# A change to a kernel

A Trainium2 kernel in Tile. Each change is traced through the code before it is run; then its result is given, and at the end why.

## The inputs

From the reference program:

~~~python
D_MODEL = 1024
BATCH = 1
SEQ = 256
DEPTH = 1
MEM_LEN = 256
MEM_HEADS = 4
MEM_HEAD_DIM = D_MODEL // MEM_HEADS
A_HEADS = 8
A_HEAD_DIM = 64
A_WIDTH = A_HEADS * A_HEAD_DIM
MOBA_BLOCK = 256
MOBA_TOPK = 3
B_HEADS = 4
B_QK_DIM = 64
B_V_DIM = 2 * B_QK_DIM
B_QK_WIDTH = B_HEADS * 2 * B_QK_DIM
B_WIDTH = B_HEADS * B_V_DIM
MIX_WIDTH = A_WIDTH + B_WIDTH
IN_WIDTH = 3 * A_WIDTH + 2 * B_QK_WIDTH + B_WIDTH
IN_SPLITS = [A_WIDTH, 2 * A_WIDTH, 3 * A_WIDTH, 3 * A_WIDTH + B_QK_WIDTH, 3 * A_WIDTH + 2 * B_QK_WIDTH]
N_ATT_HEADS = A_HEADS + B_HEADS
REL_BUCKETS = 32
REL_MAX_DIST = 128
D_FF = -(-8 * D_MODEL // (3 * 256)) * 256
Q_BLOCK = 128
EPS = 1e-6
NEG_INF = -1e30
kernel_name = "hybrid_moba_diffattn_parallel_heads"
_drawn_inputs = setup_inputs
def setup_inputs(seed: int = 0) -> dict:
    key = jax.random.key(seed)
    ks = jax.random.split(key, 24)
    f32 = jnp.float32
    def w(k, shape, fan_in):
        return jax.random.normal(k, shape, f32) * (fan_in ** -0.5)
    def gain(k, shape):
        return 1.0 + 0.02 * jax.random.normal(k, shape, f32)
    return {
        "x": jax.random.normal(ks[0], (BATCH, SEQ, D_MODEL), f32),
        "mem": jax.random.normal(ks[1], (BATCH, MEM_LEN, D_MODEL), f32),
        "mix_norm_g": gain(ks[2], (DEPTH, D_MODEL)),
        "w_in": w(ks[3], (DEPTH, D_MODEL, IN_WIDTH), D_MODEL),
        "moba_out_g": gain(ks[4], (DEPTH, A_WIDTH)),
        "diff_lambda": 0.1 * jax.random.normal(ks[5], (DEPTH, 4, B_QK_DIM), f32),
        "diff_subln_g": gain(ks[6], (DEPTH, B_V_DIM)),
        "w_out": w(ks[7], (DEPTH, MIX_WIDTH, D_MODEL), MIX_WIDTH),
        "rel_bias_table": 0.5 * jax.random.normal(ks[8], (REL_BUCKETS, N_ATT_HEADS), f32),
        "cross_norm_g": gain(ks[9], (DEPTH, D_MODEL)),
        "mem_norm_g": gain(ks[10], (DEPTH, D_MODEL)),
        "w_cq": w(ks[11], (DEPTH, D_MODEL, MEM_HEADS * MEM_HEAD_DIM), D_MODEL),
        "w_ck": w(ks[12], (DEPTH, D_MODEL, MEM_HEADS * MEM_HEAD_DIM), D_MODEL),
        "w_cv": w(ks[13], (DEPTH, D_MODEL, MEM_HEADS * MEM_HEAD_DIM), D_MODEL),
        "w_co": w(ks[14], (DEPTH, MEM_HEADS * MEM_HEAD_DIM, D_MODEL), MEM_HEADS * MEM_HEAD_DIM),
        "ffn_norm_g": gain(ks[15], (DEPTH, D_MODEL)),
        "w_gate": w(ks[16], (DEPTH, D_MODEL, D_FF), D_MODEL),
        "w_up": w(ks[17], (DEPTH, D_MODEL, D_FF), D_MODEL),
        "w_down": w(ks[18], (DEPTH, D_FF, D_MODEL), D_FF),
        "final_norm_g": gain(ks[19], (D_MODEL,)),
    }
def setup_inputs(seed=0):
    import zlib
    import numpy as np
    out = dict(_drawn_inputs(seed))
    spreads = {}
    factors = {'moba_out_g': 5.146,
     'diff_subln_g': 5.799,
     'cross_norm_g': 8.0,
     'mem_norm_g': 8.0,
     'ffn_norm_g': 4.955,
     'final_norm_g': 2.853}
    for name, (base, spread) in spreads.items():
        noise = np.random.default_rng([zlib.crc32(name.encode()), seed]).standard_normal(out[name].shape)
        drawn = base * np.exp(spread * noise) if base else spread * noise
        out[name] = __import__('jax').numpy.asarray(drawn.astype(out[name].dtype))
    for name, factor in factors.items():
        out[name] = (out[name] * factor).astype(out[name].dtype)
    return out
~~~

## The kernel

This version passes the check below. Parts that the changes do not touch are left out, as marked.

~~~python
import math
from contextlib import ExitStack
import numpy as np
import concourse.bass as bass
import concourse.tile as tile
from concourse import mybir
from concourse.masks import make_identity
from concourse._compat import with_exitstack
FT = mybir.dt.float32
FR = mybir.dt.float32r
AF = mybir.ActivationFunctionType
OP = mybir.AluOpType
AX = mybir.AxisListType
P = 128
D = 1024
S = 256
KT = D // P
FF = 2816
NFF = FF // P
EPS = 1e-6
NWARM = 6
RATE = 0.625
NEG = -1e30
LAMBDA_INIT = 0.8 - 0.6 * math.exp(0.0)
def rel_buckets():
    n = np.arange(S)
    big = np.maximum(n, 16).astype(np.float32) / np.float32(16)
    large = 16 + (np.log(big) / np.float32(math.log(128 / 16)) * np.float32(16)).astype(np.int32)
    return np.where(n < 16, n, np.minimum(large, 31))
@with_exitstack
def layer(ctx: ExitStack, tc: tile.TileContext, x, mem, mix_norm_g, w_in, moba_out_g, diff_lambda,
          diff_subln_g, w_out, rel_bias_table, cross_norm_g, mem_norm_g, w_cq, w_ck, w_cv, w_co,
          ffn_norm_g, w_gate, w_up, w_down, final_norm_g, out):
    nc = tc.nc
    ctx.enter_context(tc.manual_schedule())
    const = ctx.enter_context(tc.tile_pool(name="const", bufs=1))
    slots = ctx.enter_context(tc.tile_pool(name="slots", bufs=1))
    wpool = ctx.enter_context(tc.tile_pool(name="wpool", bufs=3))
    small = ctx.enter_context(tc.tile_pool(name="small", bufs=3))
    dram = ctx.enter_context(tc.tile_pool(name="dram", bufs=1, space=bass.MemoryType.DRAM))
    ps = ctx.enter_context(tc.tile_pool(name="ps", bufs=1, space=bass.MemoryType.PSUM))
    def slot(i, dt=FR):
        return slots.tile([P, KT, S], dt, name=f"b{i}", tag=f"b{i}")
    def acc(name="acc"):
        return ps.tile([P, 2, 256], FT, name=name, tag="acc", bufs=3)
    def att(name="att"):
        return ps.tile([P, 2, 256], FT, name=name, tag="att", bufs=3)
    def obank(name="ob"):
        return ps.tile([P, 512], FT, name=name, tag="ob", bufs=2)
    chunks = []
    def cols(w, c):
        return w[0, :, c * 256:(c + 1) * 256].rearrange("(k p) c -> p k c", p=P), (KT, 256)
    def rows(w, r, c, nk, nc_):
        return (w[0, r * P:(r + nk) * P, c * nc_:(c + 1) * nc_].rearrange("(k p) c -> p k c", p=P),
                (nk, nc_))
    for base in (0, 6):
        qk = [cols(w_in, base + i) for i in range(4)]
        chunks += [qk[0], qk[2], qk[1], qk[3]]
        v0 = 2 if base == 0 else 5
        chunks += [rows(w_in, 0, v0, 4, 512), rows(w_in, 4, v0, 4, 512)]
    chunks += [cols(w_ck, i) for i in range(4)]
# ... lines 62 to 69 left out
    NP = 4
    raws, ready = {}, {}
    state = {"dma": 0, "part": 0, "use": 0, "done": 0, "slot": 0, "credit": 0.0, "pool": ()}
    def wdma(parts=1):
        i = state["dma"]
        if i >= len(chunks):
            return
        state["dma"] = i + 1
        src, (a, b) = chunks[i]
        t = wpool.tile([P, a, b], FT, name="wr", tag="wr")
        n = a // parts
        for q in range(parts):
            nc.sync.dma_start(t[:, q * n:(q + 1) * n, :], src[:, q * n:(q + 1) * n, :])
        raws[i] = t
    held = []
    def wflush():
        while held:
            eng, l, t, h = held.pop()
            eng.tensor_tensor(l, t, h, op=OP.subtract)
    def wpart():
# ... lines 90 to 95 left out
        if q == 0:
            ready[i] = (wpool.tile([P, a, b], FR, name="wh", tag="wh"),
                        wpool.tile([P, a, b], FR, name="wl", tag="wl"))
# ... lines 99 to 102 left out
        held.append((nc.gpsimd if q in state["pool"] else nc.vector, l, t, h))
# ... lines 104 to 106 left out
    todo = {}
    def at(slot, fn, *args):
        todo.setdefault(max(slot, state["slot"] + 1), []).append((fn, args))
    def later(n, fn, *args):
        at(state["slot"] + n, fn, *args)
    def tick():
        state["slot"] += 1
        for fn, args in todo.pop(state["slot"], ()):
            fn(*args)
        use = state["use"]
        lead = state["part"] - NP * use
        state["credit"] += 0.5 if lead >= 6 or state["slot"] < 24 else 0.5625
        while state["credit"] >= 1.0:
            state["credit"] -= 1.0
            if state["part"] < NP * (state["done"] + 3):
                wpart()
    def wuse():
        i = state["use"]
        state["use"] = i + 1
        if i:
            while state["part"] < NP * (i + 1):
                wpart()
            if state["part"] == NP * (i + 1):
                wflush()
        return ready[i]
    def run(steps, done=True):
        for n, (fn, args) in enumerate(steps):
            fn(*args)
            if done and n == len(steps) - 1:
                state["done"] += 1
            tick()
    tT = const.tile([12, 32], FT, name="tT")
    nc.gpsimd.dma_start(tT, rel_bias_table.rearrange("b h -> h b"))
    gvA = const.tile([8, P], FT, name="gvA")
# ... lines 141 to 147 left out
    w0 = wpool.tile([P, wa_, wb_], FT, name="wr", tag="wr")
# ... lines 149 to 155 left out
    wdma()
    memn = slot(3, FT)
    warm = const.tile([P, 1], FT, name="warm")
    nc.vector.memset(warm, 0.0)
    nc.scalar.activation(warm, warm, AF.Exp)
    still = const.tile([P, 512], mybir.dt.bfloat16, name="still")
    nc.vector.memset(still, 0.0)
    clock = obank("clock")
    for _ in range(NWARM):
        nc.tensor.matmul(clock, still[:, 0:P], still, start=True, stop=True)
    ident = const.tile([P, P], FT, name="ident")
    make_identity(nc, ident)
    ones = const.tile([P, P], FT, name="ones")
    nc.gpsimd.memset(ones, 1.0)
    mhalf = const.tile([P, 8], FT, name="mhalf")
    nc.gpsimd.memset(mhalf, -0.5)
    gvB = const.tile([29, P], FT, name="gvB")
# ... lines 173 to 177 left out
    lp = const.tile([P, 4, 64], FT, name="lp")
    nc.sync.dma_start(lp.rearrange("p a b -> p (a b)"),
                        bass.AP(tensor=diff_lambda.tensor, offset=diff_lambda.offset,
                                ap=[[0, P], [1, 256]]))
    mixer = ExitStack()
    mx = mixer.enter_context(tc.tile_pool(name="mixer", bufs=1))
    strip = mx.tile([12, 384], FT, name="strip")
    bias = mx.tile([P, 12, 256], FT, name="bias")
# ... lines 186 to 193 left out
    strip_d = dram.tile([nr, 12, 384], FT, name="strip_d")
    nc.sync.dma_start(strip_d.rearrange("r h c -> h r c"), strip[:, None, :].to_broadcast([12, nr, 384]))
    sd = strip_d[:, :, :]
    def bias_load(h0, n):
        for q in range(P // nr):
            nc.sync.dma_start(bias[q * nr:(q + 1) * nr, h0:h0 + n, :], bass.AP(
                tensor=sd.tensor, offset=sd.offset + 127 - q * nr + 384 * h0,
                ap=[[12 * 384 - 1, nr], [384, n], [1, 256]]))
    sq = const.tile([P, D], FT, name="sq")
    gT = const.tile([P, 37], FT, name="gT")
    G_MIX, G_CROSS, G_MEM, G_FFN, G_MOBA, G_SUB = 0, 8, 16, 24, 32, 36
    def g(i):
        return gT[:, i:i + 1]
    def load_g(gv, r, n):
        gp = obank("gp")
        nc.tensor.transpose(gp[:, 0:n], gv, ident[:n, :n])
        nc.vector.tensor_copy(gT[:, r:r + n], gp[:, 0:n])
    def load_g_rest():
        load_g(gvB, 8, 29)
        nc.vector.tensor_scalar(gT[:, 36:37], gT[:, 36:37], 1.0 - LAMBDA_INIT, None, op0=OP.mult)
    def rstd(ssum, n, width, name):
        t = small.tile([P, n], FT, name=name + "v", tag=f"rv{n}")
        nc.vector.tensor_scalar(t, ssum, 1.0 / width, EPS, op0=OP.mult, op1=OP.add)
        r = const.tile([P, n], FT, name=name)
        nc.gpsimd.tensor_tensor(r, t, mhalf[:, :n], op=OP.pow)
        return r
    def row_bcast(r2, name):
        pr = obank("pr").rearrange("p (a b) -> p a b", a=2)
        for t in range(2):
            nc.tensor.transpose(pr[:, 0, t * P:(t + 1) * P], r2[:, t:t + 1].to_broadcast([P, P]), ident)
        R = const.tile([P, 1, 256], FT, name=name)
        nc.scalar.activation(R[:, 0, :], pr[:, 0, :], AF.Copy)
        return R
    def transposed(src, j, bank):
        for a in range(2):
            for t in range(2):
                nc.tensor.transpose(bank[:, a, t * P:(t + 1) * P],
                                    src[:, t, (2 * j + a) * P:(2 * j + a + 1) * P], ident)
    def split_g(dH, dL, j, srcs, gi):
        for k, a in ((2 * j, 0), (2 * j + 1, 1)):
            nc.scalar.activation(dH[:, k, :], srcs[:, a, :], AF.Copy, scale=g(gi + k))
        for k, a in ((2 * j, 0), (2 * j + 1, 1)):
            nc.vector.scalar_tensor_tensor(dL[:, k, :], srcs[:, a, :], g(gi + k), dH[:, k, :],
                                           op0=OP.mult, op1=OP.subtract)
    def split(dH, dL, src):
        nc.scalar.activation(dH, src, AF.Copy)
        nc.vector.tensor_tensor(dL, src, dH, op=OP.subtract)
    def ws(o, w, a, k, first, last):
        (h, l), (aH, aL) = w, a
        for c in range(2):
            cs = slice(c * P, (c + 1) * P)
            for q, (m, b) in enumerate(((h, aH), (h, aL), (l, aH))):
                nc.tensor.matmul(o[:, c, :], m[:, k, cs], b[:, k, :], start=first and c == 0 and q == 0,
                                 stop=last and q == 2, skip_group_check=True)
    def ws_steps(o, w, a, kts=range(KT)):
        return [(ws, (o, w, a, k, k == 0, k == KT - 1)) for k in kts]
    def as_(o, a, ka, ts, w, kw, cs, start, stop):
        (aH, aL), (h, l) = a, w
        for q, (m, b) in enumerate(((aH, h), (aL, h), (aH, l))):
            nc.tensor.matmul(o, m[:, ka, ts], b[:, kw, cs], start=start and q == 0,
                             stop=stop and q == 2, skip_group_check=True)
    def flat(t):
        return t.rearrange("p a b -> p (a b)")
    xT = const.tile([P, KT, S], FT, name="xT")
    hH, hL = slot(1), slot(2)
    h = (hH, hL)
    def x_t(j):
        b = att("xb") if j < 3 else obank("xb").rearrange("p (a b) -> p a b", a=2)
        transposed(xv, j, b)
        xs = xT[:, 2 * j:2 * j + 2, :]
        if j == 0:
            split_g(hH, hL, j, b, G_MIX)
            at(3, nc.vector.tensor_copy, xs, b)
            return
        if j % 2:
            nc.scalar.activation(xs, b, AF.Copy)
        else:
            nc.vector.tensor_copy(xs, b)
        split_g(hH, hL, j, xs, G_MIX)
    RX = {}
    def x_stats():
        ss = const.tile([P, 2], FT, name="ssx")
        for t in range(2):
            nc.scalar.activation(sq, xv[:, t, :], AF.Square, accum_out=ss[:, t:t + 1])
        RX[1] = rstd(ss, 2, D, "rx")
    def x_row():
        RX[0] = row_bcast(RX[1], "RX")
    lam = const.tile([P, 1], FT, name="lam")
    nlam = const.tile([P, 1], FT, name="nlam")
    def load_lambda():
        ls = const.tile([P, 4], FT, name="ls")
        for i in range(2):
            nc.vector.scalar_tensor_tensor(sq[:, :64], lp[:, 2 * i, :], 1.0, lp[:, 2 * i + 1, :], op0=OP.mult,
                                           op1=OP.mult, accum_out=ls[:, i:i + 1])
        nc.scalar.activation(ls[:, 2:4], ls[:, 0:2], AF.Exp)
        nc.vector.tensor_sub(lam, ls[:, 2:3], ls[:, 3:4])
        nc.vector.tensor_scalar(nlam, lam, LAMBDA_INIT, -1.0, op0=OP.add, op1=OP.mult)
    QK = {}
    KS = slot(0).rearrange("p a b -> p (a b)").rearrange("p (n c h s) -> p n c h s", n=2, c=2, h=2)
    def half(r):
        return slice(64 * r, 64 * r + 64)
    def qk_evac(o, name, is_q):
        d = mx.tile([P, 2, 256], FT, name=name, tag="q" if is_q else "k", bufs=2)
        R = RX[0].to_broadcast([P, 2, 256])
        if is_q:
            nc.vector.scalar_tensor_tensor(d, o, 0.125, R, op0=OP.mult, op1=OP.mult)
            later(1, q_high, name, d)
        else:
            nc.vector.tensor_tensor(d, o, R, op=OP.mult)
            later(1, k_high, name, d)
    def q_high(name, d):
        qs = mx.tile([P, 2, 2, P], FR, name="qs", tag="qs", bufs=2)
        for r in range(2):
            for to in (half(r), half(1 - r)):
                nc.scalar.activation(qs[to, :, r, :], d[half(r), :, P:], AF.Copy)
        later(1, q_low, name, d, qs)
    def q_low(name, d, qs):
        ql = mx.tile([P, 2, P], FR, name="ql", tag="ql", bufs=2)
        for r in range(2):
            nc.vector.tensor_tensor(ql[half(r)], d[half(r), :, P:], qs[half(r), :, r, :], op=OP.subtract)
        QK[name] = d, qs, ql
    def k_high(name, d):
        ks = KS[:, int(name[-1])]
        for r in range(2):
            nc.scalar.activation(ks[half(r), :, r, :], d[half(r)], AF.Copy)
        later(1, k_low, name, d, ks)
    def k_low(name, d, ks):
        for r in range(2):
            nc.vector.tensor_tensor(ks[half(1 - r), :, r, :], d[half(r)], ks[half(r), :, r, :], op=OP.subtract)
        QK[name] = d, ks
    def qk_chunk(name, is_q, delay=1):
        w = wuse()
        o = acc()
        run(ws_steps(o, w, h))
        later(delay, qk_evac, o, name, is_q)
    V = slot(7, FT).rearrange("p a b -> p (a b)").rearrange("p (m t c) -> p m t c", m=2, t=2)
    def as_chunks(a):
        os_ = [acc(), acc()]
        for k4 in range(2):
            w = wuse()
            run([(as_, (flat(os_[t]), a, 4 * k4 + k, slice(t * P, (t + 1) * P), w, k, slice(0, 512),
                        k4 == 0 and k == 0, k4 == 1 and k == 3)) for k in range(4) for t in range(2)])
        return os_
    def v_chunk(m):
        os_ = as_chunks(h)
        for t in range(2):
            nc.scalar.activation(V[:, m, t, :], flat(os_[t]), AF.Copy, scale=RX[1][:, t:t + 1])
    lsum = const.tile([P, 16, 2], FT, name="lsum")
    rl = const.tile([P, 16, 2], FT, name="rl")
    E, PT = {}, {}
    def logits(i, bh, q, k, c, r):
        (qT, qs, ql), (kT, ks) = QK[q], QK[k]
        rs = half(r)
        b = flat(att())
        nc.tensor.matmul(b[:, 0:P], qT[rs, c, 0:P], kT[rs, c, 0:P], start=True, stop=True)
        nc.tensor.matmul(b[:, P:3 * P], qs[:, c, r, :], ks[:, c, r, :], start=True, stop=False)
        nc.tensor.matmul(b[:, P:3 * P], ql[rs, c, :], ks[rs, c, r, :], start=False, stop=True)
        e = mx.tile([P, 384], FT, name="e", tag="e", bufs=5)
        nm = small.tile([P, 2], FT, name="nm", tag="nm", bufs=4)
        for t in range(2):
            cs = slice(t * P, t * P + (t + 1) * P)
            nc.vector.tensor_tensor_reduce(out=e[:, cs], in0=b[:, cs], in1=bias[:, bh, (1 - t) * P:256],
                                           op0=OP.add, op1=OP.min, scale=-1.0, scalar=3e38,
                                           accum_out=nm[:, t:t + 1])
        E[i] = e
        later(1, numer, i, e, nm)
    def numer(i, e, nm):
        for t in range(2):
            cs = slice(t * P, t * P + (t + 1) * P)
            nc.scalar.activation(e[:, cs], e[:, cs], AF.Exp, bias=nm[:, t:t + 1], scale=-1.0,
                                 accum_out=lsum[:, i, t:t + 1])
    def p_t(i):
        e = E.pop(i)
        b = flat(att())
        for q in range(3):
            nc.tensor.transpose(b[:, q * P:(q + 1) * P], e[:, q * P:(q + 1) * P], ident)
        PT[i] = mx.tile([P, 384], FT, name="pt", tag="pt", bufs=8)
        nc.scalar.activation(PT[i], b[:, 0:384], AF.Copy)
    def pv(i, m, key, w):
        pt, v, o = PT.pop(i), V[:, m], O[key]
        hd = i if key == "a" else (i - 8) // 2
        cs = slice(hd * w, hd * w + w)
        nc.tensor.matmul(o[0][:, cs], pt[:, 0:P], v[:, 0, cs], start=True, stop=True)
        nc.tensor.matmul(o[1][:, cs], pt[:, P:2 * P], v[:, 0, cs], start=True, stop=False)
        nc.tensor.matmul(o[1][:, cs], pt[:, 2 * P:3 * P], v[:, 1, cs], start=False, stop=True)
    def diff_mix(hd):
        i0, i1 = 8 + 2 * hd, 9 + 2 * hd
        e0, e1 = E[i0], E.pop(i1)
        c = rl[:, i1, :]
        nc.vector.reciprocal(rl[:, i0:i1 + 1, :], lsum[:, i0:i1 + 1, :])
        nc.vector.scalar_tensor_tensor(c, c, nlam, lsum[:, i0, :], op0=OP.mult, op1=OP.mult)
        for t in range(2):
            cs = slice(t * P, t * P + (t + 1) * P)
            nc.vector.scalar_tensor_tensor(e0[:, cs], e1[:, cs], c[:, t:t + 1], e0[:, cs],
                                           op0=OP.mult, op1=OP.add)
    on = slot(6, FT).rearrange("p a b -> p (a b)").rearrange("p (m t c) -> p m t c", m=2, t=2)
    O = {}
    ssa = const.tile([P, 2], FT, name="ssa")
    def moba_norm(t):
        if t == 0:
            nc.vector.reciprocal(rl[:, 0:8, :], lsum[:, 0:8, :])
        nc.vector.tensor_tensor(on[:, 0, t, :].rearrange("p (h d) -> p h d", d=64),
                                O["a"][t].rearrange("p (h d) -> p h d", d=64),
                                rl[:, 0:8, t:t + 1].to_broadcast([P, 8, 64]), op=OP.mult)
        later(1, lambda: nc.scalar.activation(sq[:, :512], on[:, 0, t, :], AF.Square, accum_out=ssa[:, t:t + 1]))
    def moba_rstd():
        O["ra"] = rstd(ssa, 2, 512, "ra")
    def moba_scale():
        for t in range(2):
            nc.vector.tensor_scalar(on[:, 0, t, :], on[:, 0, t, :], O["ra"][:, t:t + 1], None, op0=OP.mult)
    ssb = const.tile([P, 2, 4], FT, name="ssb")
    rd = const.tile([P, 2, 4], FT, name="rd")
    def diff_stats(t):
        for hd in range(4):
            nc.scalar.activation(sq[:, :P], O["b"][t][:, hd * P:(hd + 1) * P], AF.Square,
                                 accum_out=ssb[:, t, hd:hd + 1])
    def diff_rstd():
        for t in range(2):
            nc.vector.tensor_copy(rd[:, t, :], rl[:, 8:16:2, t])
        nc.vector.tensor_tensor(ssb, ssb, rd, op=OP.mult)
        nc.vector.tensor_tensor(ssb, ssb, rd, op=OP.mult)
        O["rb"] = rstd(ssb.rearrange("p a b -> p (a b)"), 8, P, "rb")
    def diff_scale():
        nc.vector.tensor_tensor(rd.rearrange("p a b -> p (a b)"), rd.rearrange("p a b -> p (a b)"), O["rb"],
                                op=OP.mult)
        for t in range(2):
            nc.vector.tensor_tensor(on[:, 1, t, :].rearrange("p (h d) -> p h d", d=P),
                                    O["b"][t].rearrange("p (h d) -> p h d", d=P),
                                    rd[:, t, :, None].to_broadcast([P, 4, P]), op=OP.mult)
    M = {}
    def mix_t(e2):
        if "mix" not in M:
            M["mix"] = (slot(1), slot(2))
        mixH, mixL = M["mix"]
        bank = att()
        for a in range(2):
            e = 2 * e2 + a
            for t in range(2):
                nc.tensor.transpose(bank[:, a, t * P:(t + 1) * P],
                                    on[:, e // 4, t, (e % 4) * P:(e % 4 + 1) * P], ident)
        for a in range(2):
            e = 2 * e2 + a
            gi = g(G_MOBA + e) if e < 4 else g(G_SUB)
            nc.scalar.activation(mixH[:, e, :], bank[:, a, :], AF.Copy, scale=gi)
        for a in range(2):
            e = 2 * e2 + a
            gi = g(G_MOBA + e) if e < 4 else g(G_SUB)
            nc.vector.scalar_tensor_tensor(mixL[:, e, :], bank[:, a, :], gi, mixH[:, e, :],
                                           op0=OP.mult, op1=OP.subtract)
    memv = flat(memn).rearrange("p (t c) -> p t c", t=2)
    def mem_load():
        nc.sync.dma_start(memv, mem[0].rearrange("(t p) c -> p t c", p=P))
    ssm = const.tile([P, 2], FT, name="ssm")
    def mem_stats(t):
        nc.scalar.activation(sq, memv[:, t, :], AF.Square, accum_out=ssm[:, t:t + 1])
    def mem_rstd():
        M["r"] = rstd(ssm, 2, D, "rm")
    def mem_scale(t):
        nc.vector.tensor_scalar(memv[:, t, :], memv[:, t, :], M["r"][:, t:t + 1], None, op0=OP.mult)
    m = (slot(4), slot(5))
    def mem_t(j):
        bank = att()
        transposed(memv, j, bank)
        split_g(*m, j, bank, G_MEM)
    at(9, x_stats)
    at(20, x_row)
    at(13, load_g_rest)
# ... lines 461 to 465 left out
    for i in range(8):
        at(28 + 4 * i, logits, i, i, f"qa{i // 4}", f"ka{i // 4}", i // 2 % 2, i % 2)
        at(34 + 4 * i, p_t, i)
        at((51, 52, 53, 54, 56, 59, 63, 67)[i], pv, i, 0, "a", 64)
    for t in range(2):
# ... lines 471 to 474 left out
    def heads(key):
        O[key] = [obank("oh"), obank("oh")]
    at(50, heads, "a")
    at(98, moba_norm, 0)
# ... lines 479 to 486 left out
    at(102, heads, "b")
    for hd in range(4):
        at((76, 80, 93, 97)[hd], diff_mix, hd)
        at((80, 84, 97, 101)[hd], p_t, 8 + 2 * hd)
        at((104, 105, 106, 107)[hd], pv, 8 + 2 * hd, 1, "b", P)
    for t in range(2):
        at(110 + t, diff_stats, t)
# ... lines 494 to 501 left out
    x_t(1)
    state["pool"] = (2, 3)
    for _ in range(3):
        wpart()
        wflush()
    for _ in range(NWARM // 2):
        nc.tensor.matmul(clock, still[:, 0:P], still, start=True, stop=True)
    state["credit"] = -3.0
    def pool_share(*q):
        state["pool"] = q
    at(1, x_t, 2)
    at(2, x_t, 3)
    at(2, pool_share)
    qk_chunk("qa0", True, 13)
    qk_chunk("ka0", False, 6)
    qk_chunk("qa1", True)
    qk_chunk("ka1", False)
    v_chunk(0)
    qk_chunk("qb0", True)
    qk_chunk("kb0", False)
    qk_chunk("qb1", True)
    qk_chunk("kb1", False)
    v_chunk(1)
    KH, KL = slot(0), slot(3)
    for c in range(4):
        w = wuse()
        o = acc()
        run(ws_steps(o, w, m))
        split(KH[:, 2 * c:2 * c + 2, :], KL[:, 2 * c:2 * c + 2, :], o)
    mixer.close()
    late = ctx.enter_context(tc.tile_pool(name="late", bufs=1))
    cross = ExitStack()
    cx = cross.enter_context(tc.tile_pool(name="cross", bufs=1))
    def cross_ops():
        return tuple(cx.tile([P, KT, S], FR, name="c" + n, tag="c" + n) for n in "HL")
    gfin = late.tile([P, D], FT, name="gfin")
    at(400, lambda: nc.gpsimd.dma_start(gfin, bass.AP(
        tensor=final_norm_g.tensor, offset=final_norm_g.offset, ap=[[0, P], [1, D]])))
    VH, VL = (flat(slot(i)).rearrange("p (t c) -> p t c", t=2) for i in (6, 7))
    def mem_v(c):
        os_ = as_chunks(m)
        for t in range(2):
            split(VH[:, t, c * 512:(c + 1) * 512], VL[:, t, c * 512:(c + 1) * 512], flat(os_[t]))
    mem_v(0)
    def pair(a, evac, by_k=False, late_kts=(6, 7)):
        w0, w1 = wuse(), wuse()
        o = [acc(), acc()]
        early = [k for k in range(KT) if k not in late_kts]
        if by_k:
            run([st for k in early for i, w in enumerate((w0, w1)) for st in ws_steps(o[i], w, a, [k])],
                done=False)
        else:
            for i, w in enumerate((w0, w1)):
                run(ws_steps(o[i], w, a, early), done=False)
        for i, w in enumerate((w0, w1)):
            run(ws_steps(o[i], w, a, late_kts))
            evac(i, o[i])
    def single(a, evac, i):
        w = wuse()
        o = acc()
        run(ws_steps(o, w, a))
        evac(i, o)
    def residual(sqacc, dH, dL, gi):
        def evac(i, o):
            xs = xT[:, 2 * i:2 * i + 2, :]
            nc.vector.tensor_tensor(xs, o, xs, op=OP.add)
            split_g(dH, dL, i, xs, gi)
            if i == 0:
                nc.scalar.activation(sqacc, xs, AF.Square)
                return
            s2 = late.tile([P, 2, 256], FT, name="s2", tag="s2", bufs=2)
            nc.scalar.activation(s2, xs, AF.Square)
            nc.vector.tensor_tensor(sqacc, sqacc, s2, op=OP.add)
            if i == 3:
                nc.vector.tensor_tensor(sqacc[:, 0, :], sqacc[:, 0, :], sqacc[:, 1, :], op=OP.add)
        return evac
    def token_rstd(sqacc, name):
        b = att()
        for t in range(2):
            nc.tensor.matmul(b[:, 0, 2 * t:2 * t + 2], sqacc[:, 0, t * P:(t + 1) * P], ones[:, 0:2],
                             start=True, stop=True)
        c = small.tile([P, 2], FT, name="tr", tag="tr", bufs=2)
        nc.vector.tensor_copy(c, b[:, 0, 0:4:2])
        return rstd(c, 2, D, name)
    h2 = cross_ops()
    sqa = const.tile([P, 2, 256], FT, name="sqa")
    ev = residual(sqa, *h2, G_CROSS)
    for i in range(4):
        single(M["mix"], ev, i)
    q2 = (slot(1), slot(2))
    def q_evac(i, o):
        split(q2[0][:, 2 * i:2 * i + 2, :], q2[1][:, 2 * i:2 * i + 2, :], o)
    r1s = const.tile([P, 2], FT, name="r1s")
    def cross_rstd():
        r1 = token_rstd(sqa, "r1")
        nc.vector.tensor_scalar(r1s, r1, 1.0 / 16.0, None, op0=OP.mult)
    lc = const.tile([P, 4, 2], FT, name="lc")
    PC, PS = {}, {}
    def cross_logits(hd):
        b = att()
        for t in range(2):
            n = 0
            for kt in (2 * hd, 2 * hd + 1):
                for a, k in ((q2[0], KH), (q2[1], KH), (q2[0], KL)):
                    nc.tensor.matmul(b[:, t, :], a[:, kt, t * P:(t + 1) * P], k[:, kt, :],
                                     start=n == 0, stop=n == 5)
                    n += 1
        nm = small.tile([P, 2], FT, name="nmc", tag="nmc", bufs=4)
        nc.vector.tensor_reduce(nm, b, axis=AX.X, op=OP.max, negate=True)
        nc.vector.tensor_tensor(nm, nm, r1s, op=OP.mult)
        later(1, cross_numer, hd, b, nm)
    def cross_numer(hd, b, nm):
        e = cx.tile([P, 2, 256], FT, name="ec", tag="ec", bufs=3)
        for t in range(2):
            nc.scalar.activation(e[:, t, :], b[:, t, :], AF.Exp, bias=nm[:, t:t + 1],
                                 scale=r1s[:, t:t + 1], accum_out=lc[:, hd, t:t + 1])
        later(1, cross_norm, hd, e)
    def cross_norm(hd, e):
        rc = small.tile([P, 2], FT, name="rc", tag="rc", bufs=4)
        nc.vector.reciprocal(rc, lc[:, hd, :])
        for t in range(2):
            nc.vector.tensor_scalar(e[:, t, :], e[:, t, :], rc[:, t:t + 1], None, op0=OP.mult)
        PC[hd] = e
    def cross_t(hd):
        e = PC.pop(hd)
        b = att()
        for mt in range(2):
            for t in range(2):
                nc.tensor.transpose(b[:, mt, t * P:(t + 1) * P], e[:, t, mt * P:(mt + 1) * P], ident)
        PS[hd] = (cx.tile([P, 2, 256], FR, name="pH", tag="pH", bufs=3),
                  cx.tile([P, 2, 256], FR, name="pL", tag="pL", bufs=3))
        split(*PS[hd], b)
    oT = []
    def cross_pv(hd):
        if not oT:
            oT.extend(cross_ops())
        pH, pL = PS.pop(hd)
        o = obank("oc").rearrange("p (a b) -> p a b", a=2)
        for dv in range(2):
            cs = slice(hd * 256 + dv * P, hd * 256 + (dv + 1) * P)
            n = 0
            for mt in range(2):
                for v, p_ in ((VH, pH), (VH, pL), (VL, pH)):
                    nc.tensor.matmul(o[:, dv, :], v[:, mt, cs], p_[:, mt, :], start=n == 0, stop=n == 5)
                    n += 1
        split(oT[0][:, 2 * hd:2 * hd + 2, :], oT[1][:, 2 * hd:2 * hd + 2, :], o)
    later(7, cross_rstd)
    for n, fn, hd in ((19, cross_logits, 0), (22, cross_logits, 1), (25, cross_t, 0), (27, cross_t, 1),
                      (28, cross_logits, 2), (34, cross_t, 2), (35, cross_pv, 0), (37, cross_logits, 3),
                      (39, cross_pv, 1), (43, cross_t, 3), (51, cross_pv, 2), (53, cross_pv, 3)):
        later(n, fn, hd)
    pair(h2, q_evac)
    single(h2, q_evac, 2)
    single(h2, q_evac, 3)
    mem_v(1)
    h3 = (slot(1), slot(2))
    sqb = const.tile([P, 2, 256], FT, name="sqb")
    ev = residual(sqb, *h3, G_FFN)
    pair(oT, ev, True)
    for i in (2, 3):
        single(oT, ev, i)
    cross.close()
    ff = ctx.enter_context(tc.tile_pool(name="ff", bufs=1))
    aHs = [slot(3), slot(4), slot(6)]
    aLs = [slot(5), slot(7), ff.tile([P, 6, S], FR, name="aL")]
    def act(j):
        k = 2 * j % KT
        return aHs[2 * j // KT][:, k:k + 2, :], aLs[2 * j // KT][:, k:k + 2, :]
    R2 = {}
    def glu(j, og, ou):
        R = R2[0].to_broadcast([P, 2, 256])
        t1 = ff.tile([P, 2, 256], FT, name="t1", tag="t1", bufs=2)
        sg = ff.tile([P, 2, 256], FT, name="sg", tag="sg", bufs=2)
        ag = ff.tile([P, 2, 256], FT, name="ag", tag="ag", bufs=2)
        nc.vector.tensor_tensor(t1, og, R, op=OP.mult)
        nc.scalar.activation(sg, t1, AF.Silu)
        nc.vector.tensor_tensor(sg, sg, R, op=OP.mult)
        nc.vector.tensor_tensor(ag, ou, sg, op=OP.mult)
        split(*act(j), ag)
    def ffn_rstd():
        R2[1] = token_rstd(sqb, "r2")
    def ffn_row():
        R2[0] = row_bcast(R2[1], "R2")
    x2n = slot(0, FT)
    x2v = flat(x2n).rearrange("p (t c) -> p t c", t=2)
    def x2_t(i):
        b = obank("xb")
        for q in range(4):
            t, k = divmod(i * 4 + q, KT)
            nc.tensor.transpose(b[:, q * P:(q + 1) * P], xT[:, k, t * P:(t + 1) * P], ident)
        nc.scalar.activation(flat(x2n)[:, i * 512:(i + 1) * 512], b, AF.Copy)
    later(10, ffn_rstd)
    later(15, ffn_row)
    box = []
    pair(h3, lambda i, o: box.append(o))
    glu(0, *box)
    for j in range(1, NFF // 2):
        og, ou = acc(), att()
        if j <= 4:
            later(5, x2_t, j - 1)
        for o in (og, ou):
            w = wuse()
            run(ws_steps(o, w, h3))
        glu(j, og, ou)
    ys = [{0: flat(acc("y")), 512: flat(acc("y"))},
          {0: flat(att("y")), 512: flat(att("y")), 768: obank("y")}]
    PIECES = (((0, 512), (512, 512)), ((0, 512), (512, 256), (768, 256)))
    nd = NFF // 2
    ssf = const.tile([P, 6], FT, name="ssf")
    def down(w, j, t, lo, n, ks=range(2)):
        o = ys[t][lo][:, 0:n]
        for k in ks:
            as_(o, act(j), k, slice(t * P, (t + 1) * P), w, k, slice(lo, lo + n),
                j == 0 and k == 0, j == nd - 1 and k == 1)
    z = ff.tile([P, 2, D], FT, name="z")
    part = const.tile([P, 4], FT, name="part")
    def fin_sum(t, i, lo, n):
        xs = x2v[:, t, lo:lo + n]
        ss = ssf[:, 3 * t + i:3 * t + i + 1]
        nc.vector.tensor_tensor(xs, ys[t][lo][:, 0:n], xs, op=OP.add)
        nc.scalar.activation(sq[:, :n], xs, AF.Square, accum_out=ss)
        nc.vector.tensor_tensor(z[:, t, lo:lo + n], xs, gfin[:, lo:lo + n], op=OP.mult)
        if i == 0:
            nc.vector.tensor_scalar(part[:, 0:1], ss, 1.0 / D, EPS, op0=OP.mult, op1=OP.add)
        else:
            nc.vector.scalar_tensor_tensor(part[:, i:i + 1], ss, 1.0 / D, part[:, i - 1:i], op0=OP.mult,
                                           op1=OP.add)
    def fin_out(t, n):
        rf = const.tile([P, 1], FT, name=f"rf{t}")
        nc.gpsimd.tensor_tensor(rf, part[:, n - 1:n], mhalf[:, 0:1], op=OP.pow)
        for c, (lo, hi) in enumerate(((0, 320), (320, 640), (640, 1024))):
            zs = z[:, t, lo:hi]
            if c < 2:
                nc.vector.tensor_scalar(zs, zs, rf, None, op0=OP.mult)
                nc.sync.dma_start(out[0, t * P:(t + 1) * P, lo:hi], zs)
            else:
                nc.scalar.activation(zs, zs, AF.Copy, scale=rf)
                nc.scalar.dma_start(out[0, t * P:(t + 1) * P, lo:hi], zs)
    for j in range(nd - 2):
        w = wuse()
        run([(down, (w, j, t, lo, n, [k])) for k in range(2) for t in range(2) for lo, n in PIECES[t]])
# ... lines 743 to 751 left out
_INS = ['x', 'mem', 'mix_norm_g', 'w_in', 'moba_out_g', 'diff_lambda', 'diff_subln_g', 'w_out',
        'rel_bias_table', 'cross_norm_g', 'mem_norm_g', 'w_cq', 'w_ck', 'w_cv', 'w_co', 'ffn_norm_g',
        'w_gate', 'w_up', 'w_down', 'final_norm_g']
_OUTS = [((1, 256, 1024), 'float32')]
def kernel(**inputs):
# ... lines 757 to 763 left out
    for name in _INS:
        a = _np.ascontiguousarray(inputs[name])
        arrays[f"in_{name}_dram"] = a
        args.append(nc.dram_tensor(f"in_{name}_dram", a.shape, _mybir.dt.from_np(a.dtype),
                                   kind="ExternalInput").ap())
    for i, (shape, dtype) in enumerate(_OUTS):
        dt = _mybir.dt.from_np(_np.dtype(dtype))
        args.append(nc.dram_tensor(f"out_{i}_dram", shape, dt, kind="ExternalOutput").ap())
# ... lines 772 to 776 left out
~~~

## The check

Each version is built for the chip and then run in the instruction-level simulator with its race detector on. The run must end, and the outputs must be finite and agree with the reference within bounds. A version can fail by a data race, a semaphore race, a deadlock, NaN or inf, wrong values, a read of memory that it has not written, or a refusal by the build. The simulator fills memory that was never written with NaN and refuses most reads of bytes that still belong to an earlier tile. Tile gives a tile its slot at its first write; tiles of one tag take their slots in the order in which the code first writes them, while other ready work may be reordered; a deadlock over slots is found when the kernel is built.

## Change 1, to the kernel above

~~~diff
--- before.py
+++ after.py
@@ -19,7 +19,6 @@
 NFF = FF // P
 EPS = 1e-6
 NWARM = 6
-RATE = 0.625
 NEG = -1e30
 LAMBDA_INIT = 0.8 - 0.6 * math.exp(0.0)
 def rel_buckets():
@@ -39,12 +38,18 @@
     small = ctx.enter_context(tc.tile_pool(name="small", bufs=3))
     dram = ctx.enter_context(tc.tile_pool(name="dram", bufs=1, space=bass.MemoryType.DRAM))
     ps = ctx.enter_context(tc.tile_pool(name="ps", bufs=1, space=bass.MemoryType.PSUM))
+    banks = ExitStack()
+    pa = banks.enter_context(tc.tile_pool(name="pa", bufs=1, space=bass.MemoryType.PSUM))
     def slot(i, dt=FR):
         return slots.tile([P, KT, S], dt, name=f"b{i}", tag=f"b{i}")
+    def dual(i):
+        return slots.tile([P, KT, 2, S], FR, name=f"d{i}", tag=f"d{i}")
+    def parts(d):
+        return d[:, :, 0, :], d[:, :, 1, :]
     def acc(name="acc"):
-        return ps.tile([P, 2, 256], FT, name=name, tag="acc", bufs=3)
+        return pa.tile([P, 2, 512], FT, name=name, tag="acc", bufs=2)
     def att(name="att"):
-        return ps.tile([P, 2, 256], FT, name=name, tag="att", bufs=3)
+        return pa.tile([P, 2, 256], FT, name=name, tag="att", bufs=2)
     def obank(name="ob"):
         return ps.tile([P, 512], FT, name=name, tag="ob", bufs=2)
     chunks = []
@@ -160,7 +165,7 @@
     nc.scalar.activation(warm, warm, AF.Exp)
     still = const.tile([P, 512], mybir.dt.bfloat16, name="still")
     nc.vector.memset(still, 0.0)
-    clock = obank("clock")
+    clock = acc("clock")[:, 0, :]
     for _ in range(NWARM):
         nc.tensor.matmul(clock, still[:, 0:P], still, start=True, stop=True)
     ident = const.tile([P, P], FT, name="ident")
@@ -239,14 +244,24 @@
         nc.scalar.activation(dH, src, AF.Copy)
         nc.vector.tensor_tensor(dL, src, dH, op=OP.subtract)
     def ws(o, w, a, k, first, last):
-        (h, l), (aH, aL) = w, a
+        h, l = w
         for c in range(2):
             cs = slice(c * P, (c + 1) * P)
-            for q, (m, b) in enumerate(((h, aH), (h, aL), (l, aH))):
-                nc.tensor.matmul(o[:, c, :], m[:, k, cs], b[:, k, :], start=first and c == 0 and q == 0,
-                                 stop=last and q == 2, skip_group_check=True)
+            nc.tensor.matmul(o[:, c, :], h[:, k, cs], flat(a[:, k]), start=first, stop=last,
+                             skip_group_check=True)
+            nc.tensor.matmul(o[:, c, 0:256], l[:, k, cs], a[:, k, 0, :], start=False, stop=last,
+                             skip_group_check=True)
     def ws_steps(o, w, a, kts=range(KT)):
         return [(ws, (o, w, a, k, k == 0, k == KT - 1)) for k in kts]
+    def halves(o):
+        return o[:, :, 0:256], o[:, :, 256:512]
+    def add_halves(s, o):
+        nc.scalar.activation(s, o[:, :, 256:512], AF.Copy)
+        nc.vector.tensor_tensor(s, o[:, :, 0:256], s, op=OP.add)
+    def whole(o, pool):
+        s = pool.tile([P, 2, 256], FT, name="whole", tag="whole", bufs=2)
+        add_halves(s, o)
+        return s
     def as_(o, a, ka, ts, w, kw, cs, start, stop):
         (aH, aL), (h, l) = a, w
         for q, (m, b) in enumerate(((aH, h), (aL, h), (aH, l))):
@@ -255,10 +270,10 @@
     def flat(t):
         return t.rearrange("p a b -> p (a b)")
     xT = const.tile([P, KT, S], FT, name="xT")
-    hH, hL = slot(1), slot(2)
-    h = (hH, hL)
+    h = dual(0)
+    hH, hL = parts(h)
     def x_t(j):
-        b = att("xb") if j < 3 else obank("xb").rearrange("p (a b) -> p a b", a=2)
+        b = att("xb") if j < 2 else obank("xb").rearrange("p (a b) -> p a b", a=2)
         transposed(xv, j, b)
         xs = xT[:, 2 * j:2 * j + 2, :]
         if j == 0:
@@ -292,14 +307,20 @@
     KS = slot(0).rearrange("p a b -> p (a b)").rearrange("p (n c h s) -> p n c h s", n=2, c=2, h=2)
     def half(r):
         return slice(64 * r, 64 * r + 64)
-    def qk_evac(o, name, is_q):
+    def qk_evac(o, name, is_q, delay):
         d = mx.tile([P, 2, 256], FT, name=name, tag="q" if is_q else "k", bufs=2)
+        add_halves(d, o)
+        if delay > 1:
+            later(delay - 1, qk_scale, d, name, is_q)
+        else:
+            qk_scale(d, name, is_q)
+    def qk_scale(d, name, is_q):
         R = RX[0].to_broadcast([P, 2, 256])
         if is_q:
-            nc.vector.scalar_tensor_tensor(d, o, 0.125, R, op0=OP.mult, op1=OP.mult)
+            nc.vector.scalar_tensor_tensor(d, d, 0.125, R, op0=OP.mult, op1=OP.mult)
             later(1, q_high, name, d)
         else:
-            nc.vector.tensor_tensor(d, o, R, op=OP.mult)
+            nc.vector.tensor_tensor(d, d, R, op=OP.mult)
             later(1, k_high, name, d)
     def q_high(name, d):
         qs = mx.tile([P, 2, 2, P], FR, name="qs", tag="qs", bufs=2)
@@ -325,19 +346,20 @@
         w = wuse()
         o = acc()
         run(ws_steps(o, w, h))
-        later(delay, qk_evac, o, name, is_q)
+        later(1, qk_evac, o, name, is_q, delay)
     V = slot(7, FT).rearrange("p a b -> p (a b)").rearrange("p (m t c) -> p m t c", m=2, t=2)
     def as_chunks(a):
-        os_ = [acc(), acc()]
+        o = acc()
+        os_ = [o[:, t, :] for t in range(2)]
         for k4 in range(2):
             w = wuse()
-            run([(as_, (flat(os_[t]), a, 4 * k4 + k, slice(t * P, (t + 1) * P), w, k, slice(0, 512),
+            run([(as_, (os_[t], parts(a), 4 * k4 + k, slice(t * P, (t + 1) * P), w, k, slice(0, 512),
                         k4 == 0 and k == 0, k4 == 1 and k == 3)) for k in range(4) for t in range(2)])
         return os_
     def v_chunk(m):
         os_ = as_chunks(h)
         for t in range(2):
-            nc.scalar.activation(V[:, m, t, :], flat(os_[t]), AF.Copy, scale=RX[1][:, t:t + 1])
+            nc.scalar.activation(V[:, m, t, :], os_[t], AF.Copy, scale=RX[1][:, t:t + 1])
     lsum = const.tile([P, 16, 2], FT, name="lsum")
     rl = const.tile([P, 16, 2], FT, name="rl")
     E, PT = {}, {}
@@ -423,8 +445,8 @@
     M = {}
     def mix_t(e2):
         if "mix" not in M:
-            M["mix"] = (slot(1), slot(2))
-        mixH, mixL = M["mix"]
+            M["mix"] = dual(0)
+        mixH, mixL = parts(M["mix"])
         bank = att()
         for a in range(2):
             e = 2 * e2 + a
@@ -450,11 +472,11 @@
         M["r"] = rstd(ssm, 2, D, "rm")
     def mem_scale(t):
         nc.vector.tensor_scalar(memv[:, t, :], memv[:, t, :], M["r"][:, t:t + 1], None, op0=OP.mult)
-    m = (slot(4), slot(5))
+    m = dual(1)
     def mem_t(j):
         bank = att()
         transposed(memv, j, bank)
-        split_g(*m, j, bank, G_MEM)
+        split_g(*parts(m), j, bank, G_MEM)
     at(9, x_stats)
     at(20, x_row)
     at(13, load_g_rest)
@@ -487,7 +509,7 @@
     at(102, heads, "b")
     for hd in range(4):
         at((76, 80, 93, 97)[hd], diff_mix, hd)
-        at((80, 84, 97, 101)[hd], p_t, 8 + 2 * hd)
+        at((82, 86, 99, 101)[hd], p_t, 8 + 2 * hd)
         at((104, 105, 106, 107)[hd], pv, 8 + 2 * hd, 1, "b", P)
     for t in range(2):
         at(110 + t, diff_stats, t)
@@ -527,13 +549,15 @@
         w = wuse()
         o = acc()
         run(ws_steps(o, w, m))
-        split(KH[:, 2 * c:2 * c + 2, :], KL[:, 2 * c:2 * c + 2, :], o)
+        s = sq[:, c % 2 * 512:(c % 2 + 1) * 512].rearrange("p (a b) -> p a b", a=2)
+        add_halves(s, o)
+        split(KH[:, 2 * c:2 * c + 2, :], KL[:, 2 * c:2 * c + 2, :], s)
     mixer.close()
     late = ctx.enter_context(tc.tile_pool(name="late", bufs=1))
     cross = ExitStack()
     cx = cross.enter_context(tc.tile_pool(name="cross", bufs=1))
     def cross_ops():
-        return tuple(cx.tile([P, KT, S], FR, name="c" + n, tag="c" + n) for n in "HL")
+        return cx.tile([P, KT, 2, S], FR, name="cd", tag="cd")
     gfin = late.tile([P, D], FT, name="gfin")
     at(400, lambda: nc.gpsimd.dma_start(gfin, bass.AP(
         tensor=final_norm_g.tensor, offset=final_norm_g.offset, ap=[[0, P], [1, D]])))
@@ -541,11 +565,11 @@
     def mem_v(c):
         os_ = as_chunks(m)
         for t in range(2):
-            split(VH[:, t, c * 512:(c + 1) * 512], VL[:, t, c * 512:(c + 1) * 512], flat(os_[t]))
+            split(VH[:, t, c * 512:(c + 1) * 512], VL[:, t, c * 512:(c + 1) * 512], os_[t])
     mem_v(0)
-    def pair(a, evac, by_k=False, late_kts=(6, 7)):
+    def pair(a, evac, by_k=False, late_kts=(6, 7), new=acc):
         w0, w1 = wuse(), wuse()
-        o = [acc(), acc()]
+        o = [new(), new()]
         early = [k for k in range(KT) if k not in late_kts]
         if by_k:
             run([st for k in early for i, w in enumerate((w0, w1)) for st in ws_steps(o[i], w, a, [k])],
@@ -564,7 +588,8 @@
     def residual(sqacc, dH, dL, gi):
         def evac(i, o):
             xs = xT[:, 2 * i:2 * i + 2, :]
-            nc.vector.tensor_tensor(xs, o, xs, op=OP.add)
+            for part in halves(o):
+                nc.vector.tensor_tensor(xs, part, xs, op=OP.add)
             split_g(dH, dL, i, xs, gi)
             if i == 0:
                 nc.scalar.activation(sqacc, xs, AF.Square)
@@ -576,20 +601,21 @@
                 nc.vector.tensor_tensor(sqacc[:, 0, :], sqacc[:, 0, :], sqacc[:, 1, :], op=OP.add)
         return evac
     def token_rstd(sqacc, name):
-        b = att()
-        for t in range(2):
-            nc.tensor.matmul(b[:, 0, 2 * t:2 * t + 2], sqacc[:, 0, t * P:(t + 1) * P], ones[:, 0:2],
+        b = obank("tr")
+        for t in range(2):
+            nc.tensor.matmul(b[:, 2 * t:2 * t + 2], sqacc[:, 0, t * P:(t + 1) * P], ones[:, 0:2],
                              start=True, stop=True)
         c = small.tile([P, 2], FT, name="tr", tag="tr", bufs=2)
-        nc.vector.tensor_copy(c, b[:, 0, 0:4:2])
+        nc.vector.tensor_copy(c, b[:, 0:4:2])
         return rstd(c, 2, D, name)
     h2 = cross_ops()
     sqa = const.tile([P, 2, 256], FT, name="sqa")
-    ev = residual(sqa, *h2, G_CROSS)
+    ev = residual(sqa, *parts(h2), G_CROSS)
     for i in range(4):
         single(M["mix"], ev, i)
-    q2 = (slot(1), slot(2))
+    q2 = parts(dual(0))
     def q_evac(i, o):
+        o = whole(o, cx)
         split(q2[0][:, 2 * i:2 * i + 2, :], q2[1][:, 2 * i:2 * i + 2, :], o)
     r1s = const.tile([P, 2], FT, name="r1s")
     def cross_rstd():
@@ -634,7 +660,8 @@
     oT = []
     def cross_pv(hd):
         if not oT:
-            oT.extend(cross_ops())
+            oT.append(cross_ops())
+            oT.extend(parts(oT[0]))
         pH, pL = PS.pop(hd)
         o = obank("oc").rearrange("p (a b) -> p a b", a=2)
         for dv in range(2):
@@ -644,7 +671,7 @@
                 for v, p_ in ((VH, pH), (VH, pL), (VL, pH)):
                     nc.tensor.matmul(o[:, dv, :], v[:, mt, cs], p_[:, mt, :], start=n == 0, stop=n == 5)
                     n += 1
-        split(oT[0][:, 2 * hd:2 * hd + 2, :], oT[1][:, 2 * hd:2 * hd + 2, :], o)
+        split(oT[1][:, 2 * hd:2 * hd + 2, :], oT[2][:, 2 * hd:2 * hd + 2, :], o)
     later(7, cross_rstd)
     for n, fn, hd in ((19, cross_logits, 0), (22, cross_logits, 1), (25, cross_t, 0), (27, cross_t, 1),
                       (28, cross_logits, 2), (34, cross_t, 2), (35, cross_pv, 0), (37, cross_logits, 3),
@@ -654,30 +681,44 @@
     single(h2, q_evac, 2)
     single(h2, q_evac, 3)
     mem_v(1)
-    h3 = (slot(1), slot(2))
+    h3 = dual(0)
     sqb = const.tile([P, 2, 256], FT, name="sqb")
-    ev = residual(sqb, *h3, G_FFN)
-    pair(oT, ev, True)
+    ev = residual(sqb, *parts(h3), G_FFN)
+    pair(oT[0], ev, True)
     for i in (2, 3):
-        single(oT, ev, i)
+        single(oT[0], ev, i)
     cross.close()
+    banks.close()
+    pf = ctx.enter_context(tc.tile_pool(name="pf", bufs=1, space=bass.MemoryType.PSUM))
     ff = ctx.enter_context(tc.tile_pool(name="ff", bufs=1))
-    aHs = [slot(3), slot(4), slot(6)]
-    aLs = [slot(5), slot(7), ff.tile([P, 6, S], FR, name="aL")]
+    a0, a1 = (flat(slot(i)).rearrange("p (k s) -> p k s", s=S) for i in (3, 6))
+    d1 = dual(1).rearrange("p a b s -> p (a b) s")
+    aHs = [a0, a1, d1[:, 0:KT]]
+    aLs = [d1[:, KT:2 * KT], slot(7), ff.tile([P, 6, S], FR, name="aL")]
     def act(j):
         k = 2 * j % KT
         return aHs[2 * j // KT][:, k:k + 2, :], aLs[2 * j // KT][:, k:k + 2, :]
     R2 = {}
-    def glu(j, og, ou):
-        R = R2[0].to_broadcast([P, 2, 256])
-        t1 = ff.tile([P, 2, 256], FT, name="t1", tag="t1", bufs=2)
+    hs = ff.tile([P, KT, 2, S], FR, name="hs")
+    def fac(name="fac"):
+        return pf.tile([P, 2, 512], FT, name=name, tag="fac", bufs=3)
+    def scale_h(i):
+        t = ff.tile([P, 2, 256], FT, name="hx", tag="hx")
+        nc.vector.tensor_tensor(t, xT[:, 2 * i:2 * i + 2, :], R2[0].to_broadcast([P, 2, 256]), op=OP.mult)
+        split_g(*parts(hs), i, t, G_FFN)
+    def gate_evac(o, scaled):
+        t = whole(o, ff)
+        if not scaled:
+            nc.vector.tensor_tensor(t, t, R2[0].to_broadcast([P, 2, 256]), op=OP.mult)
         sg = ff.tile([P, 2, 256], FT, name="sg", tag="sg", bufs=2)
-        ag = ff.tile([P, 2, 256], FT, name="ag", tag="ag", bufs=2)
-        nc.vector.tensor_tensor(t1, og, R, op=OP.mult)
-        nc.scalar.activation(sg, t1, AF.Silu)
-        nc.vector.tensor_tensor(sg, sg, R, op=OP.mult)
-        nc.vector.tensor_tensor(ag, ou, sg, op=OP.mult)
-        split(*act(j), ag)
+        nc.scalar.activation(sg, t, AF.Silu)
+        if not scaled:
+            nc.vector.tensor_tensor(sg, sg, R2[0].to_broadcast([P, 2, 256]), op=OP.mult)
+        return sg
+    def up_evac(j, o, sg):
+        t = whole(o, ff)
+        nc.vector.tensor_tensor(t, t, sg, op=OP.mult)
+        split(*act(j), t)
     def ffn_rstd():
         R2[1] = token_rstd(sqb, "r2")
     def ffn_row():
@@ -692,19 +733,25 @@
         nc.scalar.activation(flat(x2n)[:, i * 512:(i + 1) * 512], b, AF.Copy)
     later(10, ffn_rstd)
     later(15, ffn_row)
+    for i in range(4):
+        later(17 + 3 * i, scale_h, i)
     box = []
-    pair(h3, lambda i, o: box.append(o))
-    glu(0, *box)
+    pair(h3, lambda i, o: box.append(o), new=fac)
+    up_evac(0, box[1], gate_evac(box[0], False))
     for j in range(1, NFF // 2):
-        og, ou = acc(), att()
         if j <= 4:
             later(5, x2_t, j - 1)
-        for o in (og, ou):
+        a, scaled = (h3, False) if j == 1 else (hs, True)
+        for side in range(2):
             w = wuse()
-            run(ws_steps(o, w, h3))
-        glu(j, og, ou)
-    ys = [{0: flat(acc("y")), 512: flat(acc("y"))},
-          {0: flat(att("y")), 512: flat(att("y")), 768: obank("y")}]
+            o = fac()
+            run(ws_steps(o, w, a))
+            if side == 0:
+                sg = gate_evac(o, scaled)
+            else:
+                up_evac(j, o, sg)
+    y0, y1 = fac("y"), fac("y")
+    ys = [{0: y0[:, 0, :], 512: y0[:, 1, :]}, {0: y1[:, 0, :], 512: y1[:, 1, :], 768: obank("y")}]
     PIECES = (((0, 512), (512, 512)), ((0, 512), (512, 256), (768, 256)))
     nd = NFF // 2
     ssf = const.tile([P, 6], FT, name="ssf")
~~~

### Trace

1. Hunks in order.
   - `RATE` goes.
   - PSUM pool `pa` opens on `banks`. `dual`/`parts` add SBUF tags `d0`, `d1`. `acc` becomes [P,2,512] with bufs=2, and `att` has bufs=2.
   - `clock` moves from `ob` to `acc`.
   - `ws` streams 512 columns (high and low) per weight block. `halves`, `add_halves` and `whole` join the halves.
   - `h`, `M["mix"]`, `q2` and `h3` use `d0`, and `m` uses `d1`. `x_t` uses `att` for j<2.
   - `qk_evac` is split in two. `as_chunks` takes one `acc`. Three `p_t` slots move.
   - The K chunks pass through `sq`. `cross_ops` is one tile `cd`. `pair` gains `new`. `residual` adds twice. `token_rstd` uses `ob`.
   - FFN: `banks` closes and `pf` opens with `fac` (bufs=3). `hs`, `hx`, `whole` are added and the activation tiles are regrouped. `ys` lies on `fac`.

2. PSUM space. First phase: `ob` 2 banks, `acc` 2×2, `att` 2, giving 8. Second: `ob` 2, `fac` 3×2, giving 8. The Trainium skill's PSUM page gives 8 banks of 2 KiB, so both fill it exactly.

3. `ws` arithmetic. `flat(a[:, k])` is [P,512], aH then aL. `o[:, c, :]` is one whole 2 KiB bank. k=0: `start=first` for each c, now in separate banks. Does a start clear the other c's sum? The skill says the clear covers only the output's bank, so no. The l matmul on `o[:, c, 0:256]` has `start=False` after bits were set, so it adds. At k=7 the left half is h·aH + l·aH and the right is h·aL; their sum is the old three products. In `pair`, k=0 is among the early steps, so the start still comes first.

4. Evacuation. `add_halves`: ACT copies the right half to SBUF, then DVE adds the left half with `s`. DVE has one PSUM input, which is legal. ACT and DVE touch the same banks, but the DVE op reads ACT's output `s`, so it is ordered behind it. In `residual`, both adds are DVE on `xs`, in dependency. The loop name `part` is local to `evac`, so the later const `part` is not disturbed.

5. Does `acc` with two buffers block? `clock` takes the first, and its last matmul precedes `qk_chunk("qa0")`. qa0 takes the second over slots 1–8. ka0's first matmul at slot 9 reuses `clock`'s. qa0's evacuation is emitted at the tick of 9. qa1 at 17 needs it, already emitted. Middle: qb1 evacuates at 73, kb1 at 81; `v_chunk(1)` starts at 81 in qb1's buffer, and the first K chunk at 97 takes kb1's. Every release is emitted before the next taker.

6. Does `qk_scale` meet `RX[0]`? qa0: evacuation 9, scale 9+12=21. ka0: 17+5=22. `x_row` is at 20, so it is present. For delay 1 the scale follows at once (qa1 at 25), q_low at 27, logits from 28; ka1 reaches k_low at 35 and logits 4 is at 44.

7. `att` with two buffers: x_t(0) holds one to slot 3, x_t(1) the other until its copies. x_t(2) and x_t(3) now use `ob`, which `clock` left, and are consumed by their own copies. Logits, `p_t`, `mix_t`, `mem_t` read their bank in the same call. `cross_logits` holds one to its next slot: 19/20, 22/23, 28/29, 37/38; `cross_t` at 25, 27, 34, 43 fits. No third holder.

8. `p_t(8)` and `p_t(10)` slip to 82 and 86, `p_t(12)` to 99. Is an `e` buffer (5) taken earlier than freed? The `at` lines for logits 8–15 are left out. The printed part gives kb1's k_low at 83, so logits 12 cannot precede 83; e9 and e11 are freed at 76 and 80. Logits 12 can take e7's buffer, freed at 62, and logits 13 can take e9's. Logits 15 can take e8's, freed at 82; its own slot is not visible. `pv` at 104–107 follows all of them.

9. Reuse of `d0`: `h` is last read by `v_chunk(1)`, ending at 96; `mix_t` needs `on`, built from 98. `q2` is first written after the four mix singles. `h3` is written after pair(oT[0]) passes; `q2`'s last read is `cross_logits(3)` at 37 of 48 slots. `cd`: h2's last read is step 32 and the first `cross_pv` at 35 writes oT, before `pair(oT[0])` at 49. cross_pv(2) at 51 writes k 4,5, first read at step 57. cross_pv(3) at 53 writes k 6,7, read after step 60.

10. `sq` as K scratch: c%2 alternates halves; diff_stats (110, 111) write `sq[:, :P]`, between evacuations at 104 and 112. Same tile, so the accesses are tracked, and each value is consumed by `split` in that call.

11. `banks.close()` comes at relative slot 80 with all cross callbacks done by 53. Later callbacks use `ob` only: `token_rstd`, `row_bcast`, `x2_t`. No use after close on printed lines.

12. FFN. `scale_h` at 17, 20, 23, 26 after `ffn_row` at 15; `hs` is first read at step 33 (j=2). j=0 and j=1 use `h3` and apply R twice around Silu as before. For j≥2, hs already holds x·g·R, so gate and up need none. `act`: j=0 → a0[0:2], d1[8:10]; j=4 → a1, slot 7; j=10 → k=4, d1[4:6], aL[4:6]. The d1 halves are disjoint and `m` is finished after `mem_v(1)`. `fac`: 22 tiles, y0 then buffer 1, y1 buffer 2, whose evacuations are emitted. PIECES match 512-wide halves plus `ob`.

13. SBUF, which grows here. Slots b0,b3,b6,b7,d0,d1: 65536. wpool 9×8192=73728. const padded to 32: about 23776. small about 640. late 8192. ff: aL 6144, hs 16384, hx 2048, whole 4096, sg 4096, z 8192 = 40960. Sum 212832 against about 208 KiB, so it fits narrowly on the printed tiles. Left-out lines could add const tiles; lines 173–177 sit where the gvB loads would be. The mixer phase reached 163680+48128=211808 on printed tiles in the passing code, so const cannot hide much. A narrow fit, not an overflow shown.

14. Weighing. Banks, sums, slots and write-before-read all close. The riskiest new access is the 512-column matmul with its left-half addition, closed by `start=first` per bank and `start=False` for l. The leftover risk is the SBUF total in ff, then the unseen logits slots. Forecast: it passes, with a build refusal next.

Verdict before the run: it passes the check (chance of passing: 77 in 100).

### Result

The version passed the check.

## Why change 1 passed

A near version deadlocked:

~~~text
DeadlockException: Deadlock detected!
Tile acc_353 (needed by I-354, InstMatmult from kernel.py::250) is waiting for a slot of tag 'acc' (without tag= or offset=, a tile's tag is its name) of pool 'pa' (bufs=2); all of that tag's slots are held by acc_217, acc_287.
Tile wr_421 (needed by I-422, InstDMACopy from kernel.py::87) is waiting for a slot of tag 'wr' (without tag= or offset=, a tile's tag is its name) of pool 'wpool' (bufs=3); all of that tag's slots are held by wr_211, wr_284, wr_350.
If the tiles on a line above must be live at the same time, raise bufs= for their tag or give some of them another tag.
  line 814, in kernel: with _tile.TileContext(nc) as tc:
~~~

From that version to this one:

~~~diff
--- before.py
+++ after.py
@@ -308,8 +308,13 @@
     def half(r):
         return slice(64 * r, 64 * r + 64)
-    def qk_evac(o, name, is_q):
+    def qk_evac(o, name, is_q, delay):
         d = mx.tile([P, 2, 256], FT, name=name, tag="q" if is_q else "k", bufs=2)
+        add_halves(d, o)
+        if delay > 1:
+            later(delay - 1, qk_scale, d, name, is_q)
+        else:
+            qk_scale(d, name, is_q)
+    def qk_scale(d, name, is_q):
         R = RX[0].to_broadcast([P, 2, 256])
-        add_halves(d, o)
         if is_q:
             nc.vector.scalar_tensor_tensor(d, d, 0.125, R, op0=OP.mult, op1=OP.mult)
@@ -342,5 +347,5 @@
         o = acc()
         run(ws_steps(o, w, h))
-        later(delay, qk_evac, o, name, is_q)
+        later(1, qk_evac, o, name, is_q, delay)
     V = slot(7, FT).rearrange("p a b -> p (a b)").rearrange("p (m t c) -> p m t c", m=2, t=2)
     def as_chunks(a):
~~~

With `bufs=2` for `acc`, the easiest break is the projection start. The `clock` tile and qa0 take the two slots, ka0 reuses `clock`'s, and qa1 needs qa0's at its first matmul, just before tick 17. `later(1, qk_evac, o, name, is_q, delay)` puts `add_halves(d, o)` for qa0 at tick 9 and for ka0 at tick 17, so qa1 (17) and ka1 (25) each find a drained slot. Only the SBUF scale waits for `RX[0]`: `qk_scale` at 9+12=21 and 17+5=22, after `x_row` at 20.

The near version used `later(delay, qk_evac, o, name, is_q)`, so both drains stood at 8+13=21 and 16+6=22. The message has a matmul's `acc_353` waiting on `acc_217` and `acc_287`: likely qa1 on qa0 and ka0. Under `manual_schedule` the drain that would free a slot stood on ACT behind `x_row`'s copy, and that copy's transposes stood on PE behind qa1's blocked matmul. `wr_421` is likely a follow-on wait.

The earlier kernel kept the same delays safely, since `acc` had `bufs=3` and `clock` sat in `ob`: qa1 had a third slot, and ka1, at 25, needed qa0's, drained at 21. The rule comes from the message and the code: a tile keeps its slot until all its reads and writes have run, those issued later included.

On a chip. No chip run of this version is shown, and a pass in the simulator leaves that open.

The trace in hindsight. The forecast was right. Step 5 decided it: it counted qa0's evacuation at 9 against qa1 at 17, and step 6 the scale at 21 and 22 after `x_row` at 20. Step 13's sum recounts exactly: 139264+23776+640+8192+40960=212832, against about 208 KiB; the pass settles that the left-out lines did not overflow it. Step 8 rested on left-out slots for logits 8 to 15; the pass settles that too. Step 14 named the 512-column matmul as riskiest, while the near version's run shows that the drain of `acc` was the place that broke.

To carry over. When a change cuts the buffers of a PSUM tag under a manual schedule, compare, for each tile, the slot where its last read or write is issued with the slot of the first write of the tile that takes its buffer. If a late operand such as `RX[0]` delays that read, drain to SBUF first and scale later.
